# A change to a kernel

A Trainium2 kernel in raw Bass. Each change is traced through the code before it is run; then its result is given, and at the end why.

## The inputs

From the reference program:

~~~python
D_MODEL = 2048
BATCH = 1
SEQ = 256
DEPTH = 1
D_MIX = D_MODEL
D_A = D_MIX // 4
D_B = D_MIX // 4
D_C = D_MIX // 4
D_D = D_MIX // 4
GDN_HEAD_DIM = 128
GDN_HEADS = D_A // GDN_HEAD_DIM
GDN_CONV = 4
GDN_CHUNK = 64
GDN_CHUNK_LOG2 = 6
LRU_BLOCKS = 8
LRU_BLOCK_DIM = D_B // LRU_BLOCKS
LRU_CONV = 4
LRU_C = 8.0
SGU_GROUPS = 4
SGU_GROUP_DIM = D_C // SGU_GROUPS
SGU_CHUNK = 128
SCONV_WIDTH = 3
D_FF = (D_MODEL * 11) // 4
FFN_CONV = 3
IN_SIZES = (D_A, D_A, D_A, D_A, GDN_HEADS, GDN_HEADS, D_B, D_B, 2 * D_C, D_D, D_D, D_D)
N_IN = 4 * D_A + 2 * GDN_HEADS + 2 * D_B + 2 * D_C + 3 * D_D
EPS = 1e-6
HEAD_DIM = 128
ROPE_DIM = HEAD_DIM // 4
ROPE_THETA = 500000.0
BLK = 128
RMS_EPS = 1e-6
DIL_GROUPS = ((128, 1), (512, 4), (2048, 16))
N_DIL_GROUPS = len(DIL_GROUPS)
DIL_HEADS = 4
DIL_WIDTH = N_DIL_GROUPS * DIL_HEADS * HEAD_DIM
DIL_OUT = DIL_HEADS * HEAD_DIM
DIFF_HEADS = 4
DIFF_QK = DIFF_HEADS * 2 * HEAD_DIM
DIFF_OUT = DIFF_HEADS * 2 * HEAD_DIM
D_FF_2 = 5632
def setup_inputs(seed=0):
    out = dict(first_inputs(seed))
    for name, value in second_inputs(seed + 1).items():
        if name != "x":
            out[name + "_2"] = value
    return out
def setup_inputs(seed=0):
    import zlib
    import numpy as np
    out = dict(_drawn_inputs(seed))
    spreads = {}
    factors = {'lru_ba': 8.0,
     'lru_bx': 8.0,
     'sgu_ln_b': 8.0,
     'ffn_conv_b': 6.243,
     'ffn1_norm_2': 8.0,
     'mix_norm_2': 7.817,
     'dil_q_norm_2': 8.0,
     'dil_k_norm_2': 8.0,
     'diff_q_norm_2': 8.0,
     'diff_k_norm_2': 8.0,
     'diff_lk1_2': 8.0,
     'diff_lk2_2': 3.39,
     'diff_subln_2': 8.0,
     'ffn2_norm_2': 8.0}
    for name, (base, spread) in spreads.items():
        noise = np.random.default_rng([zlib.crc32(name.encode()), seed]).standard_normal(out[name].shape)
        drawn = base * np.exp(spread * noise) if base else spread * noise
        out[name] = jnp.asarray(drawn.astype(out[name].dtype))
    for name, factor in factors.items():
        out[name] = (out[name] * factor).astype(out[name].dtype)
    return out
~~~

## The kernel

This version passes the check below. Parts that the changes do not touch are left out, as marked.

~~~python
from contextlib import ExitStack
import numpy as np
import concourse.bass as bass
from concourse import mybir
F32 = mybir.dt.float32
F32R = mybir.dt.float32r
I32 = mybir.dt.int32
ALU = mybir.AluOpType
ACT = mybir.ActivationFunctionType
AX = mybir.AxisListType.X
P = 128
S = 256
# ... lines 13 to 24 left out
for _name, _n in (("pre_mix", 16), ("post_mix", 16), ("pre_ffn", 16), ("post_ffn", 16), ("ffn1_norm", 16),
                  ("mix_norm", 16), ("ffn2_norm", 16), ("gdn_conv", 48), ("gdn_norm", 1), ("lru_conv", 16),
                  ("lru_conv_b", 4), ("lru_ba", 4), ("lru_bx", 4), ("lru_lambda", 4), ("ln_w", 4), ("ln_b", 4),
                  ("sconv", 12), ("grp", 12), ("ffn_conv", 264), ("ffn_conv_b", 88), ("head_gain", 20),
# ... lines 29 to 34 left out
for _name, _n in (("ident", 128), ("ones", 128), ("causal64", 128), ("block64", 128), ("neg_strict64", 128),
# ... lines 36 to 71 left out
class Core:
    def __init__(self, nc, ctx, d):
        self.nc, self.ctx, self.d = nc, ctx, d
        self.x = self.sb("x_T", [P, KT, S], F32)
# ... lines 76 to 103 left out
        self.squared = self.sem("squared")
        self.squares_used = self.sem("squares_used")
        self.summed = self.sem("summed")
        self.carried = self.sem("carried")
        self.var_ready = self.sem("var_ready")
        self.rooted = self.sem("rooted")
# ... lines 110 to 132 left out
    def carry_wait(self, eng):
        eng.sem_inc(self.carried, 1)
# ... lines 135 to 138 left out
    def v(self, name, j=0, n=1):
        c = VECTORS[name][0] + j
        return self.vec[:, c:c + n] if isinstance(c, int) else self.vec[:, bass.ds(c, n)]
    def c(self, name):
        c, n = CONSTS[name]
        return self.const[:, c:c + n]
# ... lines 145 to 176 left out
def steps(core, eng, prod, split, lo=0, hi=None, following=None):
    hi = prod.bodies if hi is None else hi
    per = prod.per_body
    def body(i, final):
        for t in range(len(prod.tiles)):
            own = prod.of_tile(t)
            for j, (u, _) in enumerate(own):
                if j == len(own) - 1:
# ... lines 185 to 200 left out
def multiply(core, pe, prod, acc, i, t, before=None):
# ... lines 202 to 216 left out
def pe_steps(core, pe, prod, acc, lo=0, hi=None, before=None):
# ... lines 218 to 232 left out
def multiply_all(core, pe, prod, acc, before=None):
# ... lines 234 to 257 left out
def passed(core, prod, scaled=False):
# ... lines 259 to 262 left out
def square_tile(core, act, src, base, i, n, t):
    act.wait_ge(core.squares_used, i * n + (base + t + 1))
    core.carry_wait(act)
    core.nc.scalar.activation(core.sq[:, t % 2, :], src, ACT.Square).then_inc(core.squared, 1)
def add_squares(core, pool, prod, base):
    n = len(prod.tiles)
    def add(i, t):
        pool.wait_ge(core.squared, i * n + (base + t + 1))
# ... lines 271 to 281 left out
class TokenScale:
    def __init__(self, core, sum_):
        self.core, self.sum, self.norm = core, sum_, core.norms
        self.var, self.tmp = core.sq[:, 0, :], core.sq[:, 1, :]
        core.norms += 1
    def of_total(self):
        self.total_at = self.core.totals
        self.core.totals += 1
        self.sum_done = (self.core.summed, self.total_at + 1)
# ... lines 291 to 295 left out
    def sum_total(self, pe):
        core = self.core
        pe.wait_ge(core.squares_used, core.squares + 2)
        core.nc.tensor.matmul(self.sum, core.c("ones"), core.total[:, :], start=True, stop=True).then_inc(core.summed, 1)
    def sum_tile(self, pe, k):
        core = self.core
        pe.wait_ge(core.squared, self.base + k + 1)
        core.nc.tensor.matmul(self.sum, core.c("ones"), core.sq[:, k % 2, :], start=(k == 0),
                              stop=(k == KT - 1)).then_inc(core.squares_used, 1)
    def variance(self, dve):
        dve.wait_ge(*self.sum_done)
        self.core.nc.vector.tensor_scalar(self.var, self.sum, 1.0 / DM, EPS, ALU.mult,
                                          ALU.add).then_inc(self.core.var_ready, 1)
    def root(self, act):
        core = self.core
        act.wait_ge(core.var_ready, self.norm + 1)
        core.nc.scalar.activation(core.rs[:, :], self.var, ACT.Abs_reciprocal_sqrt).then_inc(core.rooted, 1)
    def refine(self, dve):
        core = self.core
        dve.wait_ge(core.rooted, self.norm + 1)
        chain = Chain(dve, core.newton)
        chain.n = 2 * self.norm
        chain.do(core.nc.vector.tensor_tensor(self.tmp, core.rs[:, :], core.rs[:, :], ALU.mult))
        chain.do(core.nc.vector.scalar_tensor_tensor(self.tmp, self.tmp, -0.5, self.var, ALU.mult, ALU.mult))
        core.nc.vector.scalar_tensor_tensor(core.rs[:, :], self.tmp, 1.5, core.rs[:, :],
# ... lines 321 to 336 left out
        self.core, self.sources, self.base = core, sources, core.parts
# ... lines 338 to 346 left out
class Normed:
    def __init__(self, core, ctx, gain, how, y=None, y_gain=None):
        self.core, self.gain, self.how, self.y, self.y_gain = core, gain, how, y, y_gain
# ... lines 350 to 359 left out
        core = self.core
# ... lines 361 to 368 left out
    def act(self, act):
        core = self.core
        if self.how == "residual":
            self.y_scale.root(act)
# ... lines 373 to 379 left out
    def dve(self, dve):
        core = self.core
        if self.how == "loaded":
            for k in range(KT):
                dve.wait_ge(core.squares_used, self.scale.base + k + 1)
                core.nc.vector.tensor_tensor(core.sq[:, k % 2, :], core.x[:, k, :], core.x[:, k, :],
                                             ALU.mult).then_inc(core.squared, 1)
# ... lines 387 to 399 left out
        core = self.core
# ... lines 401 to 454 left out
def normed_product_stage(core, prod, gain, out, following, zeros):
    nc = core.nc
    with ExitStack() as ctx:
# ... lines 458 to 464 left out
        def _(act):
            operand.act(act)
            for i, t, previous in with_previous(core, act, prod, split_high, following):
                take_cross(core, act, prod, acc, i, t)
                if not previous:
                    operand.scale.root(act)
# ... lines 471 to 489 left out
    passed(core, prod, scaled=True)
def product_add_stage(core, prod, factor, following, next_gain=None):
# ... lines 492 to 542 left out
def conv_ffn_up_stage(core, prod, operand_of, g_parts, following):
    nc = core.nc
    biased_ready, conv_ready, own = core.sem("ffn_biased_ready"), core.sem("ffn_conv_ready"), core.sem("ffn_own")
    with ExitStack() as ctx:
# ... lines 547 to 569 left out
        def _(act):
# ... lines 571 to 581 left out
            for i, t in steps(core, act, prod, split_high, 0, 1):
                take_cross(core, act, prod, acc, i, t)
                if t == 0:
                    scale.root(act)
# ... lines 586 to 599 left out
        def _(dve):
            def convolve(i, t):
                dve.wait_ge(biased_ready, i * 2 + (t + 1))
                nc.vector.scalar_tensor_tensor(conv[:, t, :], hidden[:, t, PAD - 1:PAD - 1 + S], tap(i, t, 1),
                                               conv[:, t, :], ALU.mult, ALU.add).then_inc(own, 1)
                dve.wait_ge(own, i * 2 + (t + 1))
# ... lines 606 to 614 left out
            dve.sem_inc(conv_ready, 2)
# ... lines 616 to 641 left out
    passed(core, prod, scaled=True)
def swiglu_up_stage(core, prod, operand_of, g_parts, following):
    nc = core.nc
    core.stage += 1
    with ExitStack() as ctx:
# ... lines 647 to 668 left out
        def _(act):
# ... lines 670 to 677 left out
            for i, t in steps(core, act, prod, split_high, 0, 1):
                take_cross(core, act, prod, acc, i, t)
                if t == 0:
                    scale.root(act)
# ... lines 682 to 722 left out
    passed(core, prod, scaled=True)
def start_stage(core, first):
    nc = core.nc
    inputs_loaded = core.sem("inputs_loaded")
    with nc.Block() as block:
# ... lines 728 to 737 left out
        def _(pe):
            pe.sem_inc(core.slots_free, SLOTS)
# ... lines 740 to 744 left out
        def _(dve):
            dve.sem_inc(core.acc_free, 2)
# ... lines 747 to 749 left out
        def _(pool):
            pool.sem_inc(core.z_free, 2)
            pool.sem_inc(core.squares_used, 2)
            pool.sem_inc(core.hidden_free[0], 1)
            pool.sem_inc(core.hidden_free[1], 1)
# ... lines 755 to 765 left out
def gdn_prepare_stage(core, proj, mix):
    nc = core.nc
    w_ba_loaded, conv_steps, silu_done, squared, ba_done, summed, rooted, own, gate_in, gate_exp, var_ready = (
        core.sem(f"gdn_{s}") for s in ("w_ba_loaded", "conv_steps", "silu_done", "squared", "ba_done", "summed",
                                       "rooted", "own", "gate_in", "gate_exp", "var_ready"))
    conv, small, rows = mix["conv"], mix["small"], mix["rows"]
    with ExitStack() as ctx:
        w_ba = core.sb("w_ba", [P, KT, 2 * HEADS], F32, ctx)
        spare = Region(mix["spare"])
        sq, var, tmp = spare.take(8, S), spare.take(4, S), spare.take(4, S)
# ... lines 776 to 793 left out
        def _(pe):
# ... lines 795 to 805 left out
            for g in range(2):
                pe.wait_ge(squared, g + 1)
                for j in range(2):
                    at = slice(4 * g + 2 * j, 4 * g + 2 * j + 2)
                    last = nc.tensor.matmul(ssq[:, at, :], core.c("ones"), sq[:, at, :], start=True, stop=True)
                last.then_inc(summed, 1)
        @block.scalar
        def _(act):
            for g in range(3):
# ... lines 815 to 817 left out
                if g < 2:
                    act.wait_ge(silu_done, g + 1)
                    nc.scalar.activation(sq[:, at, :], conv[:, at, :], ACT.Square).then_inc(squared, 1)
# ... lines 821 to 824 left out
            for g in range(2):
                act.wait_ge(var_ready, g + 1)
                nc.scalar.activation(sq[:, 4 * g:4 * g + 4, :], var[:, :, :], ACT.Abs_reciprocal_sqrt).then_inc(rooted, 1)
        @block.vector
        def _(dve):
# ... lines 830 to 843 left out
            chain = Chain(dve, own)
# ... lines 845 to 873 left out
            for g in range(2):
                at = slice(4 * g, 4 * g + 4)
                dve.wait_ge(summed, g + 1)
                nc.vector.tensor_scalar(var[:, :, :], ssq[:, at, :], EPS, None, ALU.add).then_inc(var_ready, 1)
                dve.wait_ge(rooted, g + 1)
                newton_rsqrt(nc, chain, sq[:, at, :], var[:, :, :], tmp[:, :, :])
                chain.do(nc.vector.scalar_tensor_tensor(conv[:, at, :], conv[:, at, :], HD ** -0.5 if g == 0 else 1.0,
                                                        sq[:, at, :], ALU.mult, ALU.mult))
def gdn_stage(core, proj, mix):
    nc = core.nc
    (diag, cols_done, cols_out, ecols, rows_done, diff_done, decay_done, masked, kk_done, qk_done, n_ready, nt_back,
     p_ready, pp_done, ppt_done, pt_ready, tt_done, tt_ready, kt_done, vt_done, k_out, v_out, w_done, w_out, u_out,
     ws_done, vn_ready, o_done, st_done, o_out, state_ready, o_sq, o_sum, o_root, z_done, own, kg_out, q_ready, o_var) = (
        core.sem(f"delta_{s}") for s in (
# ... lines 888 to 890 left out
            "st_done", "o_out", "state_ready", "o_sq", "o_sum", "o_root", "z_done", "own", "kg_out", "q_ready", "o_var"))
# ... lines 892 to 899 left out
    with ExitStack() as ctx:
# ... lines 901 to 915 left out
        def _(pe):
            nc.tensor.matmul(pa[:, 0, 0:UNITS], core.c("causal64"), g8, start=True, stop=True)
            nc.tensor.matmul(pa[:, 0, UNITS:2 * UNITS], core.c("block64"), g8, start=True, stop=True).then_inc(cols_done, 1)
            for n, (out, rhs) in enumerate(((pb, g_diag), (pc, b_diag))):
                pe.wait_ge(diag, n + 1)
                for g in range(2):
                    at = slice(G4 * g, G4 * g + G4)
                    last = nc.tensor.matmul(out[:, at, :], core.c("ones"), rhs[:, at, :], start=True, stop=True)
# ... lines 924 to 1000 left out
            for g in range(2):
                at = slice(G4 * g, G4 * g + G4)
                last = nc.tensor.matmul(pa[:, at, :], core.c("ones"), pw[0][:, at, :], start=True, stop=True)
            last.then_inc(o_sum, 1)
        @block.scalar
        def _(act):
# ... lines 1007 to 1037 left out
            nc.scalar.activation(pw[0][:, :, :], oT[:, :, :], ACT.Square).then_inc(o_sq, 1)
# ... lines 1039 to 1041 left out
            nc.scalar.activation(pw[1][:, :, :], TT[:, :, :], ACT.Abs_reciprocal_sqrt).then_inc(o_root, 1)
        @block.vector
        def _(dve):
            chain = Chain(dve, own)
# ... lines 1046 to 1119 left out
def other_mixers_stage(core, proj, mix):
    nc = core.nc
    (weights_in, w_ready, w_zero, rx_done, gates_done, log_ready, exps_done, square_arg, root_done, lru_done, gelu_done,
     mean_done, centred, var_sq, var_done, var_root, v_ready, vt_done, vt_out, sg_done, own, sc_own, sc_done, sq_done,
     sum_done, root3, var_ready) = (
        core.sem(f"mix_{s}") for s in (
            "weights_in", "w_ready", "w_zero", "rx_done", "gates_done", "log_ready", "exps_done", "square_arg",
            "root_done", "lru_done", "gelu_done", "mean_done", "centred", "var_sq", "var_done", "var_root", "v_ready",
            "vt_done", "vt_out", "sg_done", "own", "sc_own", "sc_done", "sq_done", "sum_done", "root3", "var_ready"))
    conv, small, rows = mix["conv"], mix["small"], mix["rows"]
    xc = conv[:, 12:16, :]
    with ExitStack() as ctx:
# ... lines 1132 to 1139 left out
        stat, tmp, root = (spare.take(3, S) for _ in range(3))
# ... lines 1141 to 1179 left out
        def _(pe):
# ... lines 1181 to 1186 left out
            for j in range(4):
                last = nc.tensor.matmul(p_s[:, 0, :], core.c("ones"), gelu_v[:, j, :], start=(j == 0), stop=(j == 3))
            last.then_inc(mean_done, 1)
            pe.wait_ge(var_sq, 1)
            for j in range(4):
                last = nc.tensor.matmul(p_s[:, 1, :], core.c("ones"), t_[:, j, :], start=(j == 0), stop=(j == 3))
# ... lines 1193 to 1207 left out
            for m in range(3):
                pe.wait_ge(sq_done, m + 1)
                for j in range(4):
                    last = nc.tensor.matmul(p_n[:, m, :], core.c("ones"), sq[:, m, j, :], start=(j == 0), stop=(j == 3))
                last.then_inc(sum_done, 1)
        @block.scalar
        def _(act):
# ... lines 1215 to 1225 left out
            nc.scalar.activation(t_, gelu_v, ACT.Square).then_inc(var_sq, 1)
# ... lines 1227 to 1229 left out
            nc.scalar.activation(root[:, 0, :], stat[:, 1, :], ACT.Abs_reciprocal_sqrt).then_inc(var_root, 1)
            act.wait_ge(vt_done, 1)
            nc.scalar.activation(vt, p_vt, ACT.Copy).then_inc(vt_out, 1)
            for m, ready in enumerate((lru_done, lru_done, sc_done)):
                act.wait_ge(ready, (1, 2, 1)[m])
                nc.scalar.activation(sq[:, m, :, :], outs[1 + m], ACT.Square).then_inc(sq_done, 1)
            act.wait_ge(var_ready, 2)
            nc.scalar.activation(root[:, :, :], stat[:, :, :], ACT.Abs_reciprocal_sqrt).then_inc(root3, 1)
        @block.vector
        def _(dve):
            chain = Chain(dve, own)
# ... lines 1241 to 1261 left out
            newton_rsqrt(nc, chain, root[:, 0, :], stat[:, 1, :], tmp[:, 0, :])
            for j in range(4):
                chain.add(nc.vector.scalar_tensor_tensor(gelu_v[:, j, :], gelu_v[:, j, :], core.v("ln_w", j), root[:, 0, :],
# ... lines 1265 to 1280 left out
            nc.vector.tensor_tensor(outs[2], gelu_v, gelu_u, ALU.mult).then_inc(lru_done, 1)
            dve.wait_ge(sum_done, 3)
            nc.vector.tensor_scalar(stat[:, :, :], p_n[:, 0:3, :], 1.0 / 512, EPS, ALU.mult, ALU.add).then_inc(var_ready, 1)
            dve.wait_ge(root3, 1)
            newton_rsqrt(nc, chain, root[:, :, :], stat[:, :, :], tmp[:, :, :])
            for m in range(3):
                for j in range(4):
                    out = outs[1 + m][:, j, :]
                    nc.vector.scalar_tensor_tensor(out, out, core.v("grp", 4 * m + j), root[:, m, :],
                                                   ALU.mult, ALU.mult)
DQ, DK, FQ, FK, DV, FV, G_DIL, G_DIFF = 0, 12, 24, 32, 40, 52, 60, 76
MIX_TILES = 92
MIX_ORDER = [*range(0, 24), *range(36, 52), *range(24, 36), *range(52, 92)]
GROUPS = 3
ROPE = 32
ROPE_THETA = 500000.0
DILATIONS = ((128, 1), (512, 4), (2048, 16))
LAM_INIT = 0.8 - 0.6 * float(np.exp(-0.3 * 0))
MASKED = -1e30
TWO_PI = (6.28125, 0.0019350051879882812, 3.0199159819567e-07)
ROUND = 1.5 * 2.0 ** 23
def rotary_stage(core, trig, lam):
    nc = core.nc
    pos_in, own, angle, dot_done, dot_in, exp_done = (
        core.sem(f"rotary_{s}") for s in ("pos_in", "own", "angle", "dot_done", "dot_in", "exp_done"))
    with ExitStack() as ctx:
        pos_i = core.sb("pos_i", [ROPE, S], I32, ctx)
        ang = core.sb("rotary_angle", [ROPE, S], F32, ctx)
        turns = core.sb("rotary_turns", [ROPE, 2, S], F32, ctx)
        dots = core.sb("lam_dots", [P, 2], F32, ctx)
        exps = core.sb("lam_exps", [P, 2], F32, ctx)
        p_dot = core.ps("ps_dot", [P, 2], ctx)
        block = ctx.enter_context(nc.Block())
        @block.sync
        def _(sp):
            sp.dma_start(pos_i[:, :], core.d["positions"].partition_broadcast(ROPE)).then_inc(pos_in, 16)
        @block.vector
        def _(dve):
            chain = Chain(dve, own)
            lq = core.v("lam", 0, 4)
            nc.vector.tensor_tensor(dots[:, 0:1], lq[:, 0:1], lq[:, 1:2], ALU.mult).then_inc(dot_in, 1)
            nc.vector.tensor_tensor(dots[:, 1:2], lq[:, 2:3], lq[:, 3:4], ALU.mult).then_inc(dot_in, 1)
            dve.wait_ge(pos_in, 16)
            chain.do(nc.vector.tensor_copy(ang[:, :], pos_i[:, :]))
            chain.do(nc.vector.tensor_scalar(ang[:, :], ang[:, :], core.c("inv_freq")[0:ROPE, :], None, ALU.mult))
            for j, ahead in enumerate((0.25, 0.0)):
                chain.do(nc.vector.tensor_scalar(turns[:, j, :], ang[:, :], 0.5 / float(np.pi), ahead, ALU.mult, ALU.add))
            chain.do(nc.vector.tensor_scalar(turns[:, :, :], turns[:, :, :], ROUND, None, ALU.add))
            chain.do(nc.vector.tensor_scalar(turns[:, :, :], turns[:, :, :], -ROUND, None, ALU.add))
            for j in range(2):
                chain.do(nc.vector.scalar_tensor_tensor(trig[:, j, :], turns[:, j, :], -TWO_PI[0], ang[:, :],
                                                        ALU.mult, ALU.add))
            for part in TWO_PI[1:]:
                chain.do(nc.vector.scalar_tensor_tensor(trig[:, :, :], turns[:, :, :], -part, trig[:, :, :],
                                                        ALU.mult, ALU.add))
            chain.do(nc.vector.tensor_scalar(trig[:, 0, :], trig[:, 0, :], float(np.pi / 2), None, ALU.add))
            nc.vector.tensor_scalar(trig[:, :, :], trig[:, :, :], 3.1415925, -3.1415925, ALU.min, ALU.max).then_inc(angle, 1)
            dve.wait_ge(angle, 2)
            nc.vector.tensor_scalar(trig[:, 1, :], trig[:, 1, :], core.c("rope_sign")[0:ROPE, :], None, ALU.mult)
            dve.wait_ge(exp_done, 1)
            chain.do(nc.vector.tensor_tensor(lam[:, 0:1], exps[:, 0:1], exps[:, 1:2], ALU.subtract))
            chain.do(nc.vector.tensor_scalar(lam[:, 0:1], lam[:, 0:1], LAM_INIT, None, ALU.add))
            nc.vector.tensor_scalar(lam[:, 1:3], core.v("subln", 0, 2), 1.0 - LAM_INIT, None, ALU.mult)
        @block.tensor
        def _(pe):
            pe.wait_ge(dot_in, 2)
            nc.tensor.matmul(p_dot[:, :], core.c("ones"), dots[:, :], start=True, stop=True).then_inc(dot_done, 1)
        @block.scalar
        def _(act):
            act.wait_ge(angle, 1)
            nc.scalar.activation(trig[:, :, :], trig[:, :, :], ACT.Sin).then_inc(angle, 1)
            act.wait_ge(dot_done, 1)
            nc.scalar.activation(exps[:, :], p_dot[:, :], ACT.Exp).then_inc(exp_done, 1)
def mix_in_stage(core, prod, operand_of, proj, trig, following):
    nc = core.nc
    kept, squared, summed, var_ready, rooted, own, normed, pool_own, vt_done, vt_out, rotated, swapped, back = (
        core.sem(f"heads_{s}") for s in ("x_kept", "squared", "summed", "var_ready", "rooted", "own", "normed", "pool_own",
                                         "vt_done", "vt_out", "rotated", "swapped", "back"))
    QK_BODIES, V_BODIES = DV // 2, (G_DIL - DV) // 2
    with ExitStack() as ctx:
# ... lines 1361 to 1367 stand in the diff
        scale = operand.scale
        block = ctx.enter_context(nc.Block())
        def pair(m):
            return proj[:, bass.ds(2 * m, 2), :]
        def body_scaled(eng, m):
            eng.wait_ge(core.z_free, m * 2 + (2 + core.scaled + 2))
        @block.sync
        def _(sp):
            sp.dma_start(core.d["x_kept"], core.x[:, :, :]).then_inc(kept, 16)
            stream(core, sp, prod, following)
        @block.scalar
        def _(act):
            def walk(lo, hi):
                return steps(core, act, prod, split_high, lo, hi, following=following if hi == prod.bodies else None)
            for i, t in walk(0, 1):
                take_cross(core, act, prod, acc, i, t)
# ... lines 1384 to 1402 stand in the diff
                    core.carry_wait(act)
                    nc.scalar.activation(pair(i - 1), p_v[:, :, :].rearrange("p (j b) c -> p j (b c)", b=2),
                                         ACT.Copy).then_inc(vt_out, 1)
            for i, t in walk(1, 2):
# ... lines 1407 to 1418 stand in the diff
            for i, t in walk(2 + QK_BODIES, 1 + QK_BODIES + V_BODIES):
                value_step(i, t)
                take_cross(core, act, prod, acc, i, t)
            for i, t in walk(1 + QK_BODIES + V_BODIES, prod.bodies):
                take_cross(core, act, prod, acc, i, t)
        @block.vector
        def _(dve):
            def walk(lo, hi):
                return steps(core, dve, prod, split_low, lo, hi, following=following if hi == prod.bodies else None)
            for i, t in walk(0, 1):
                take_for_scaling(core, dve, prod, acc, i, t)
                if t == 0:
                    scale.variance(dve)
                    scale.refine(dve)
            for i, t in walk(1, 1 + QK_BODIES):
                if t == 1:
                    dve.wait_ge(summed, i)
                    nc.vector.tensor_scalar(var, p_sq[:, :, :], 1.0 / HD, EPS, ALU.mult, ALU.add).then_inc(var_ready, 1)
                take_for_scaling(core, dve, prod, acc, i, t)
# ... lines 1438 to 1450 stand in the diff
                    nc.vector.stream_shuffle(swap.rearrange("p j s -> p (j s)"), y[0:ROPE, :, :].rearrange("p j s -> p (j s)"),
                                             [(p + ROPE // 2) % ROPE for p in range(ROPE)]).then_inc(swapped, 1)
            for i, t in walk(1 + QK_BODIES, prod.bodies):
                take_for_scaling(core, dve, prod, acc, i, t)
        @block.gpsimd
        def _(pool):
            def each(ap):
                return ap.unsqueeze(1).to_broadcast([ROPE, 2, S])
            pool.sem_inc(vt_out, 1)
            pool.sem_inc(vt_done, 1)
            def scale_body(i):
                for t in range(2):
                    scale_tile(core, pool, prod, proj[:, 2 * i + t, :], i, t)
            def scale_values(i):
                pool.wait_ge(vt_done, i - (QK_BODIES - 1))
                for t in range(2):
                    scale_tile(core, pool, prod, values[:, t, :], i, t)
            def rotate(i):
                here = y[0:ROPE, :, :]
                pool.wait_ge(swapped, i)
                nc.gpsimd.tensor_tensor(swap, swap, each(trig[:, 1, :]), ALU.mult).then_inc(pool_own, 1)
                nc.gpsimd.tensor_tensor(here, here, each(trig[:, 0, :]), ALU.mult).then_inc(pool_own, 1)
                pool.wait_ge(pool_own, i * 2)
                nc.gpsimd.tensor_tensor(here, here, swap, ALU.add).then_inc(rotated, 1)
            scale.ready(pool)
            scale_body(0)
            with pool.Fori(1, QK_BODIES) as i:
                scale_body(i)
                rotate(i)
            scale_values(QK_BODIES)
            rotate(QK_BODIES)
            with pool.Fori(QK_BODIES + 1, QK_BODIES + V_BODIES) as i:
                scale_values(i)
            with pool.Fori(QK_BODIES + V_BODIES, prod.bodies) as i:
                scale_body(i)
        @block.tensor
        def _(pe):
            for i, t in pe_steps(core, pe, prod, acc, 0, 1, before=operand.on(pe)):
                if t == 0:
                    operand.after_first(pe)
# ... lines 1491 to 1497 stand in the diff
                    pe.wait_ge(vt_out, i - QK_BODIES)
                    for j in range(2):
                        for half in range(HALVES):
                            last = nc.tensor.transpose(p_v[:, 2 * j + half, :], values[:, j, half * P:(half + 1) * P],
                                                       core.c("ident"))
                    last.then_inc(vt_done, 1)
            for _ in pe_steps(core, pe, prod, acc, 1 + QK_BODIES + V_BODIES):
                pass
    operand.passed()
    passed(core, prod, scaled=True)
def attention_stage(core, proj, lam):
    nc = core.nc
    (masks_in, scores_done, logits, max_ready, exp_done, probs_ready, pt_done, pt_out, pv_done, out_done, own,
     sq_ready, sum_done, var_ready, rooted) = (
        core.sem(f"attn_{s}") for s in ("masks_in", "scores_done", "logits", "max_ready", "exp_done", "probs_ready",
                                        "pt_done", "pt_out", "pv_done", "out_done", "own", "sq_ready", "sum_done",
                                        "var_ready", "rooted"))
    SCALE = HD ** -0.5
    units = [(False, h, a) for h in range(HEADS) for a in range(HALVES)] + \
            [(True, h, a) for h in range(HEADS) for a in range(HALVES)]
    def parts_of(diff):
        return 2 if diff else GROUPS
    def exps_through(n):
        return sum(2 if units[m][0] else 1 for m in range(n + 1))
    with ExitStack() as ctx:
        spare = Region(core.x[:, :, :].rearrange("p k s -> p (k s)"))
        masks = spare.take(HALVES, 4, S)
        s_buf = spare.take(2, GROUPS, S)
        pT = Region(core.h_mem[:, :, :, :].rearrange("p k c s -> p (k c s)")).take(2, 2 * GROUPS, P)
        stats = core.sb("attn_stats", [P, 2, 8], F32, ctx)
        p_s = core.ps("ps_scores", [P, 2, 4, S], ctx)
        p_t = core.ps("ps_probs_T", [P, 8, P], ctx)
        p_o = core.ps("ps_out", [P, 2, 4, P], ctx)
        block = ctx.enter_context(nc.Block())
        @block.sync
        def _(sp):
            sp.dma_start(masks[:, :, :, :], core.d["masks"]).then_inc(masks_in, 16)
        def q_tile(diff, h, j):
            return FQ + 2 * h + j if diff else DQ + 4 * j + h
        def k_tile(diff, h, j):
            return FK + 2 * h + j if diff else DK + 4 * j + h
        def out_tile(diff, h, e):
            return FQ + 2 * h + e if diff else DQ + h
        @block.tensor
        def _(pe):
            def scores(n):
                diff, h, a = units[n]
                if n >= 2:
                    pe.wait_ge(logits, n - 1)
                for j in range(parts_of(diff)):
                    last = nc.tensor.matmul(p_s[:, n % 2, j, 0:(a + 1) * P], proj[:, q_tile(diff, h, j), a * P:(a + 1) * P],
                                            proj[:, k_tile(diff, h, j), 0:(a + 1) * P], start=True, stop=True)
                last.then_inc(scores_done, 1)
            scores(0)
            for n, (diff, h, a) in enumerate(units):
                if n + 1 < len(units):
                    scores(n + 1)
                pe.wait_ge(probs_ready, n + 1)
                if n:
                    pe.wait_ge(pt_out, n)
                n_mats = 1 if diff else GROUPS
                for j in range(n_mats):
                    for b in range(a + 1):
                        last = nc.tensor.transpose(p_t[:, j * 2 + b, :], s_buf[:, n % 2, j, b * P:(b + 1) * P], core.c("ident"))
                last.then_inc(pt_done, 1)
                pe.wait_ge(pt_out, n + 1)
                if n >= 2:
                    pe.wait_ge(out_done, n - 1)
                terms = [(j, b) for j in range(n_mats) for b in range(a + 1)]
                for e in range(2 if diff else 1):
                    for m, (j, b) in enumerate(terms):
                        v = FV + 2 * h + e if diff else DV + 4 * j + h
                        last = nc.tensor.matmul(p_o[:, n % 2, e, :], proj[:, v, b * P:(b + 1) * P], pT[:, n % 2, j * 2 + b, :],
                                                start=(m == 0), stop=(m == len(terms) - 1))
                last.then_inc(pv_done, 1)
            pe.wait_ge(sq_ready, 1)
            for h in range(HEADS):
                for e in range(2):
                    last = nc.tensor.matmul(p_s[:, 0, h, :], core.c("ones"), proj[:, FK + 2 * h + e, :],
                                            start=(e == 0), stop=(e == 1))
            last.then_inc(sum_done, 1)
        @block.scalar
        def _(act):
# ... lines 1581 to 1607 left out
            nc.scalar.activation(proj[:, FK:FK + 8, :], proj[:, FQ:FQ + 8, :], ACT.Square).then_inc(sq_ready, 1)
            act.wait_ge(var_ready, 1)
            nc.scalar.activation(proj[:, FK:FK + 4, :], proj[:, FK + 4:FK + 8, :], ACT.Abs_reciprocal_sqrt).then_inc(rooted, 1)
        @block.vector
        def _(dve):
            chain = Chain(dve, own)
# ... lines 1614 to 1648 left out
            var = proj[:, FK + 4:FK + 8, :]
            y = proj[:, FK:FK + 4, :]
            nc.vector.tensor_scalar(var, p_s[:, 0, :, :], 1.0 / (2 * HD), EPS, ALU.mult, ALU.add).then_inc(var_ready, 1)
            dve.wait_ge(rooted, 1)
            newton_rsqrt(nc, chain, y, var, proj[:, DK:DK + 4, :])
# ... lines 1654 to 1656 left out
def branch_stage(core, prod, proj, y_parts, following):
    nc = core.nc
    gate_done, own, y_ready, y_high, x_back = (core.sem(f"branch_{s}") for s in ("gate_done", "own", "y_ready", "y_high", "x_back"))
    with ExitStack() as ctx:
# ... lines 1661 to 1685 left out
        def _(dve):
# ... lines 1687 to 1691 left out
            for i, t, previous in with_previous(core, dve, prod, split_low, following):
# ... lines 1693 to 1695 left out
                nc.vector.tensor_tensor(z[:, t, :], z[:, t, :], gate[:, t, :], ALU.mult).then_inc(own, 1)
                if t % 2:
                    dve.wait_ge(own, i * 4 + (t + 1))
# ... lines 1699 to 1714 left out
def constants():
    t = np.arange(P)
    same = t[:, None] // CHUNK == t[None, :] // CHUNK
    parts = {
        "ident": np.eye(P), "ones": np.ones((P, P)),
# ... lines 1720 to 1730 left out
def whole(nc, d, out):
# ... lines 1732 to 1735 left out
    def pair(i, t):
        return 2 * i + t
    with ExitStack() as ctx:
        core = Core(nc, ctx, d)
        stored = core.sem("stored")
        def proj_product(name, tiles, nk=KT, parts=None):
            return Product(tiles // 2, [nk, nk], tiles_of(name, pair), parts=parts)
# ... lines 1743 to 1755 left out
        def normed(*args, **kw):
# ... lines 1757 to 1777 left out
        conv_ffn_up_stage(core, up_product(), normed("pre_ffn", "residual", lambda k: core.arena[:, k, :], "post_mix"),
# ... lines 1779 to 1781 left out
        swiglu(1, normed("ffn1_norm", "residual", lambda k: core.h_mem[:, k, 1, :], "post_ffn"),
               proj_product("w_in_2", MIX_TILES), "mix_norm")
        with ExitStack() as c:
# ... lines 1785 to 1788 left out
            mix_in_stage(core, proj_product("w_in_2", MIX_TILES), normed("mix_norm", "prepared"), proj, trig, branch_product())
# ... lines 1790 to 1793 left out
        swiglu(2, normed("ffn2_norm", "prepared"), None)
# ... lines 1795 to 1799 left out
def kernel(**inputs):
# ... lines 1801 to 1818 left out
    vectors = {
# ... lines 1820 to 1826 left out
        "head_gain": np.concatenate([a[f"{n}_norm_2"] for n, pairs in (("dil_q", 6), ("dil_k", 6), ("diff_q", 4), ("diff_k", 4))
# ... lines 1828 to 1842 left out
~~~

## The check

Each version is built for the chip and then run in the instruction-level simulator with its race detector on. The run must end, and the outputs must be finite and agree with the reference within bounds. A version can fail by a data race, a semaphore race, a deadlock, NaN or inf, wrong values, a read of memory that it has not written, or a refusal by the build. The simulator fills memory that was never written with NaN and refuses most reads of bytes that still belong to an earlier tile.

## Change 1, to the kernel above

~~~diff
--- before.py
+++ after.py
@@ -1361,7 +1361,7 @@
         acc = core.ps(f"acc_{core.chunk}", [P, 2, 2, S], ctx)
         p_sq = core.ps("ps_heads_sq", [P, 2, S], ctx)
         p_v = core.ps("ps_heads_v", [P, 4, P], ctx)
-        y, var, tmp, swap = (core.x[:, 2 * j:2 * j + 2, :] for j in range(4))
+        y, var, tmp, swap, root = (core.x[:, 2 * j:2 * j + 2, :] for j in (0, 1, 2, 3, 5))
         swap = swap[0:ROPE, :, :]
         values = core.x[:, 8:10, :]
         operand = operand_of(ctx)
@@ -1384,19 +1384,19 @@
                 if t == 0:
                     scale.root(act)
             act.wait_ge(kept, 16)
+            act.sem_inc(back, 1)
             def head_step(i, t):
                 if t == 0:
                     body_scaled(act, i - 1)
                     core.carry_wait(act)
-                    nc.scalar.activation(y, pair(i - 1), ACT.Square).then_inc(squared, 1)
+                    nc.scalar.activation(root, pair(i - 1), ACT.Square).then_inc(squared, 1)
                 else:
                     act.wait_ge(var_ready, i)
-                    nc.scalar.activation(y, var, ACT.Abs_reciprocal_sqrt).then_inc(rooted, 1)
+                    nc.scalar.activation(root, var, ACT.Abs_reciprocal_sqrt).then_inc(rooted, 1)
             def put_back(i):
                 act.wait_ge(rotated, i - 1)
                 core.carry_wait(act)
                 nc.scalar.activation(pair(i - 2), y, ACT.Copy).then_inc(back, 1)
-                act.wait_ge(back, i - 1)
             def value_step(i, t):
                 if t == 1:
                     act.wait_ge(vt_done, i - (QK_BODIES - 1))
@@ -1407,12 +1407,12 @@
                 head_step(i, t)
                 take_cross(core, act, prod, acc, i, t)
             for i, t in walk(2, 1 + QK_BODIES):
-                if t == 0:
+                if t == 1:
                     put_back(i)
                 head_step(i, t)
                 take_cross(core, act, prod, acc, i, t)
             for i, t in walk(1 + QK_BODIES, 2 + QK_BODIES):
-                if t == 0:
+                if t == 1:
                     put_back(i)
                 value_step(i, t)
                 take_cross(core, act, prod, acc, i, t)
@@ -1438,13 +1438,14 @@
                 if t == 1:
                     here = pair(i - 1)
                     dve.wait_ge(rooted, i)
-                    nc.vector.tensor_tensor(tmp, y, y, ALU.mult).then_inc(own, 1)
+                    nc.vector.tensor_tensor(tmp, root, root, ALU.mult).then_inc(own, 1)
                     dve.wait_ge(own, i * 3 - 2)
                     nc.vector.scalar_tensor_tensor(tmp, tmp, -0.5, var, ALU.mult, ALU.mult).then_inc(own, 1)
                     dve.wait_ge(own, i * 3 - 1)
-                    nc.vector.scalar_tensor_tensor(y, tmp, 1.5, y, ALU.add, ALU.mult).then_inc(own, 1)
+                    nc.vector.scalar_tensor_tensor(root, tmp, 1.5, root, ALU.add, ALU.mult).then_inc(own, 1)
                     dve.wait_ge(own, i * 3)
-                    nc.vector.scalar_tensor_tensor(y, here, core.v("head_gain", i - 1), y, ALU.mult,
+                    dve.wait_ge(back, i)
+                    nc.vector.scalar_tensor_tensor(y, here, core.v("head_gain", i - 1), root, ALU.mult,
                                                    ALU.mult).then_inc(normed, 1)
                     dve.wait_ge(normed, i)
                     core.carry_wait(dve)
@@ -1491,7 +1492,7 @@
             for i, t in pe_steps(core, pe, prod, acc, 1, 1 + QK_BODIES):
                 if t == 0:
                     pe.wait_ge(squared, i)
-                    nc.tensor.matmul(p_sq[:, :, :], core.c("ones"), y, start=True, stop=True).then_inc(summed, 1)
+                    nc.tensor.matmul(p_sq[:, :, :], core.c("ones"), root, start=True, stop=True).then_inc(summed, 1)
             for i, t in pe_steps(core, pe, prod, acc, 1 + QK_BODIES, 1 + QK_BODIES + V_BODIES):
                 if t == 0:
                     body_scaled(pe, i - 1)
~~~

### Trace

1. The diff by hunk.
 - Views: `root` is added as `core.x[:, 10:12, :]`. `y` 0:2, `var` 2:4, `tmp` 4:6 and `swap` 6:8 keep their places.
 - ACT: `act.sem_inc(back, 1)` is added after the `kept` wait. Square and Abs_reciprocal_sqrt now write `root`. `act.wait_ge(back, i - 1)` is removed from `put_back`.
 - ACT walks: `put_back(i)` moves from t == 0 to t == 1, in bodies 2..QK_BODIES and in body 1 + QK_BODIES.
 - DVE: the Newton operations use `root`. `dve.wait_ge(back, i)` is added before the write of `y`.
 - PE: the ones matmul reads `root` instead of `y`.

2. Views. `values` is `core.x[:, 8:10, :]`, and `root` takes 10:12. `core.x` is [P, KT, S]; the norm's gain has 16 columns, one per k tile, so 10:12 is inside. Does anything else use 10:12? The DMA to `x_kept` reads all of `core.x`, and ACT waits `kept` ≥ 16 before its first Square, so the first write of `root` follows that read. In the stage's printed lines nothing else touches tiles 10 and 11. New operands are SBUF fp32 of the same shape as `y`, starting at partition 0, so they are legal wherever `y` was.

3. First definition of `root`. ACT writes it with Square in body 1, t = 0, and increments `squared`. PE waits `squared` ≥ 1 before its matmul. DVE waits `rooted` ≥ 1 before its first read. All readers come after a write; no unwritten bytes are read.

4. Semaphore `back`. The initial increment makes it 1. `put_back(i)`, for i = 2..QK_BODIES + 1, raises it to i.
 - Body 1: DVE waits `back` ≥ 1, met by the `sem_inc`. Could the copy of `put_back(2)` meet it instead? That copy waits `rotated` ≥ 1, which needs `swapped` ≥ 1, which DVE issues after passing `back` ≥ 1. It cannot.
 - Body 2: `back` ≥ 2 needs `put_back(2)`, which waits `rotated` ≥ 1. `put_back(3)` needs `rotated` ≥ 2, later than DVE's wait.
 - The last normalising body, QK_BODIES = 20 (DV is 40), waits `back` ≥ 20 from `put_back(20)`. `put_back(21)` in body 21 is waited on by no printed line.
 Each threshold has one increment that can meet it.

5. Does the moved `put_back` close a cycle? In body i, t = 1, ACT waits `rotated` ≥ i - 1. The pool gives that in `rotate(i - 1)`, before `scale_body(i)`. `rotate(i - 1)` needs `swapped` ≥ i - 1 from DVE's body i - 1, which needs `back` ≥ i - 1 from ACT's preceding body and `rooted` ≥ i - 1. All of it lies in earlier work. No cycle appears.

6. Reuse of `y`. DVE writes `y` in body i after `back` ≥ i, so the copy out of `y` in `put_back(i)` has completed. That copy followed `rotated` ≥ i - 1, so the pool's reads and writes of `y[0:ROPE]` are done too. The removed ACT wait kept Square from overwriting `y` under the copy; Square no longer writes `y`. The `y` side is closed.

7. Reuse of `root`. The readers in body i are the PE matmul, the first `tensor_tensor(tmp, root, root, ...)`, the in-place Newton update, and the last `scalar_tensor_tensor(y, here, ..., root, ...)`. The next writer is ACT's Square in body i + 1, t = 0. PE is covered: `summed` ≥ i precedes `var`, and `var_ready` ≥ i precedes ACT's next write. What holds Square of body i + 1 behind DVE's last read?

8. Before the change, `put_back(i + 1)` ran at t == 0 ahead of `head_step`. Its `act.wait_ge(rotated, i)` implied `swapped` ≥ i, hence `normed` ≥ i. Now at t == 0 ACT calls `head_step` directly, whose lines are `body_scaled(act, i - 1)`, `core.carry_wait(act)`, then Square into `root`. `carry_wait` only increments `carried`. `rotated` is first waited on at t == 1, after that Square has been issued.

9. Does `body_scaled` supply the order? For body 2 it waits `z_free` ≥ 1*2 + (2 + scaled + 2), the scaling of body 1. The pool runs `scale_body(1)` and only afterwards `rotate(1)`, which is where `swapped` ≥ 1 is waited. So body 1's scaling can finish without `swapped` reaching 1. `scale_tile` needs DVE's `take_for_scaling(1, 1)`, but DVE issues that before the `rooted` wait and the Newton chain of body 1. Middle trip, body 14: ACT waits for scaling of body 13; the pool's earlier `rotate(12)` proves only `swapped` ≥ 12, while DVE reads `root` for body 13. It is one body short every time.

10. Do the generic walks help? The inside of `steps` and `take_cross` is left out. Their arguments are the product and accumulators, not `normed`, `own` or `swapped`. The visible DVE order puts the accumulator hand-over of (i, 1) before the chain, so freeing accumulators does not prove the chain ended. PE in body i + 1 waits `squared` ≥ i + 1, which follows the contested Square. The new `back` wait runs from ACT to DVE, the opposite direction.

11. Walk of bodies 1 and 2. ACT writes rsqrt to `root` and sets `rooted` to 1, then takes cross (1, 1). DVE takes (1, 1), then runs the Newton chain on `root`. The pool meanwhile scales body 1 and raises `z_free`. ACT may then square into `root` while DVE reads or updates it. The Trainium skill says engines run in parallel and synchronize only through semaphores, so unsynchronized access to one memory is a real hazard. Matmul time may often keep the two apart, but it is not an order.

12. Other places. The last square is in body 20; body 21 has no Square, so the late `put_back(21)` has no `root` hazard. `put_back(i)` writes `pair(i - 2)`, whose DVE read ended before `normed` ≥ i - 1. `var` is read by ACT before `rooted`, and DVE rewrites it later in its own queue. These hold.

13. Weighing. The `back` count, the `y` handover and the tile range hold. The fault is ACT's Square of body i + 1 writing `root`, with nothing printed ordering it after DVE's Newton accesses of body i, first between bodies 1 and 2. With the race detector on, a data race in SBUF is the forecast; wrong values would follow only if the accesses collided unreported.

Verdict before the run: it fails with a data race (chance of passing: 6 in 100).

### Result

The version failed with a data race.

~~~text
RaceCondition: Single-core race (core 0)
WRITE(x_T) without proper synchronization with prior op READ(x_T) which is DVE instruction #1706, but this WRITE is only synchronized with DVE instructions through #1705.
Prior Instruction I-5803 : DVE TensorTensor wait:S[heads_rooted]>=R[DVE_DVE_steps_fori_5765_i_snap_5768] out=[dt.float32@x_T_set+1024:[[4096, 128], [1, 512]]] in=[dt.float32@x_T_set+2560:[[4096, 128], [1, 512]], dt.float32@x_T_set+2560:[[4096, 128], [1, 512]]] op=AluOpType.mult  update:S[heads_own]++1
Current Instruction I-5577 : ACT Activation out=[dt.float32@x_T_set+2560:[[4096, 128], [1, 512]]] in=[dt.float32@arena_set:R[Activation_tmp_5575][[23552, 128], [1, 512]], 0, 1, 0] func=ActivationFunctionType.Square  update:S[heads_squared]++1
~~~

## Trying a fix

Steps 7 to 11 found this: the message's WRITE is ACT's Square into `root` (x_T+2560, tile 10), and its READ is DVE's `tensor_tensor(tmp, root, root, ...)`. The Square needs `normed` ≥ i - 1 first, since that counts DVE's last read of the preceding body.

~~~diff
--- before.py
+++ after.py
@@ -1408,4 +1408,6 @@
                 take_cross(core, act, prod, acc, i, t)
             for i, t in walk(2, 1 + QK_BODIES):
+                if t == 0:
+                    act.wait_ge(normed, i - 1)
                 if t == 1:
                     put_back(i)
~~~

In body i, `normed` ≥ i - 1 comes from DVE's last read of `root` in body i - 1, so the Square follows the whole Newton chain. Body 1 has no earlier reader. DVE itself waits for each `normed` count before the next increment, so the count is unambiguous. The new wait asks less than the old `rotated` wait there, so a cycle is unlikely. What remains is a race hidden behind this one, perhaps in left-out lines that relied on the earlier `rotated` wait. Chance of passing: 88 in 100.

The patched version passed the check.

The run confirms that the wait on `normed` closes the race and that no other fault shows in the check; the patched version was not run on a chip. It cures the fault. The Square still need not wait for the rotation, as the change intended; what it gives up is overlap with DVE's Newton chain of the preceding body. Body 21 has no Square, so the printed lines show no other place to mend.

## Why change 1 failed

The deciding rule, from the Trainium skill's page "Trainium Architecture — The Big Picture", is that engines are ordered only by semaphores. Before the change `put_back(i)` stood at t == 0, ahead of the Square, and its wait on `rotated` ≥ i - 1 implied `swapped` and `normed` of body i - 1. On a chip the Square could overwrite values still being read (not run).

The trace in hindsight. The cause is the one forecast. Step 8 decided it, noticing that Square now precedes the `rotated` wait, and step 9 showed that `body_scaled` is one body short. Steps 9 and 10 rested partly on the left-out insides of `scale_tile`, `steps` and `take_cross`; the result confirms that they give no such order. The message does not name the trip, so "first between bodies 1 and 2" stays likely only. The pass of the patched version agrees with steps 4 to 6, whose `back` counts and handover of `y` it leaves as they were.

To carry over. When a wait is moved later in a loop body, or a buffer is renamed to relax one, list every access that the wait covered indirectly, and check that the next trip's first write is still ordered after each of them.
